# A change to a kernel

A Trainium2 kernel in raw Bass. Each change is traced through the code before it is run; then its result is given, and at the end why.

## The inputs

From the reference program:

~~~python
D_MODEL = 1024
BATCH = 1
SEQ = 512
DEPTH = 2
MLA_HEADS = 8
MLA_NOPE = 64
MLA_ROPE = 32
MLA_V = 64
MLA_Q_RANK = 768
MLA_KV_RANK = 256
DSA_HEADS = 4
DSA_DIM = 64
IDX_HEADS = 8
IDX_DIM = 32
DSA_TOPK_MAX = 256
RET_HEADS = 4
RET_DK = 64
RET_DV = 64
RET_CHUNK = 128
D_FF = 4 * D_MODEL
ROPE_THETA = 10000.0
EPS = 1e-6
Q_BLOCK = 128
MIX_WIDTH = MLA_HEADS * MLA_V + DSA_HEADS * DSA_DIM + RET_HEADS * RET_DV
MLA_COLS = (MLA_Q_RANK, MLA_KV_RANK, MLA_ROPE)
DSA_COLS = (DSA_HEADS * DSA_DIM, DSA_DIM, DSA_DIM, IDX_HEADS * IDX_DIM, IDX_DIM, IDX_HEADS)
RET_COLS = (RET_HEADS * RET_DK, RET_HEADS * RET_DK, RET_HEADS * RET_DV, RET_HEADS * RET_DV)
SPLITS = MLA_COLS + DSA_COLS + RET_COLS
IN_WIDTH = sum(SPLITS)
HEAD_DIM = 64
N_GDN = 6
N_NSA = 6
N_NSA_KV = 2
NSA_REP = N_NSA // N_NSA_KV
N_SB = 4
D_GDN = N_GDN * HEAD_DIM
D_NSA = N_NSA * HEAD_DIM
D_NSA_KV = N_NSA_KV * HEAD_DIM
D_SB = N_SB * HEAD_DIM
D_MIX = D_GDN + D_NSA + D_SB
GDN_CONV = 4
GDN_CHUNK = 64
def setup_inputs(seed=0):
    out = dict(first_inputs(seed))
    for name, value in second_inputs(seed + 1).items():
        if name != "x":
            out[name + "_2"] = value
    return out
def setup_inputs(seed=0):
    import zlib
    import numpy as np
    out = dict(_drawn_inputs(seed))
    spreads = {}
    factors = {'g_q': 6.91,
     'ln_mix_2': 4.99,
     'gdn_norm_2': 25.567,
     'nsa_pe_k_2': 8.0,
     'nsa_norm_2': 64.0,
     'sb_norm_2': 64.0,
     'ln_ffn_2': 7.472,
     'ln_ple_2': 64.0,
     'ple_norm_2': 185.747,
     'ln_final_2': 169.628,
     'nsa_pe_v_2': 8.0}
    for name, (base, spread) in spreads.items():
        noise = np.random.default_rng([zlib.crc32(name.encode()), seed]).standard_normal(out[name].shape)
        drawn = base * np.exp(spread * noise) if base else spread * noise
        out[name] = jnp.asarray(drawn.astype(out[name].dtype))
    for name, factor in factors.items():
        out[name] = (out[name] * factor).astype(out[name].dtype)
    return out
~~~

## The kernel

This version passes the check below. Parts that the changes do not touch are left out, as marked.

~~~python
import math
from contextlib import ExitStack, contextmanager
import numpy as np
import concourse.bass as bass
from concourse import mybir
from concourse.alu_op_type import AluOpType as ALU
F32 = mybir.dt.float32
F32R = mybir.dt.float32r
I32 = mybir.dt.int32
ACT = mybir.ActivationFunctionType
AX = mybir.AxisListType
P = 128
SEQ = 512
TT = SEQ // P
DM = 1024
# ... lines 16 to 19 left out
BANK = 512
# ... lines 21 to 43 left out
GDN_H, NSA_H, NSA_G, SB_H = 6, 6, 2, 4
# ... lines 45 to 69 left out
def chunks_of(rows, cols, width=512, deep=4, row0=0, col0=0):
# ... lines 71 to 81 left out
B_WEIGHTS = [
# ... lines 83 to 87 left out
    ("w_up", chunks_of(DM, B_HALF)), ("w_up", chunks_of(DM, B_HALF, col0=D_FF2)),
    ("w_down", chunks_of(B_HALF, DM)),
    ("w_up", chunks_of(DM, B_HALF, col0=B_HALF)), ("w_up", chunks_of(DM, B_HALF, col0=D_FF2 + B_HALF)),
    ("w_down", chunks_of(B_HALF, DM, row0=B_HALF // P)),
    ("w_ple", chunks_of(D_PLE, DM)), ("w_ple_gate", chunks_of(DM, DM)),
# ... lines 93 to 96 left out
def tensor(nc, name, shape, dt, **where):
    NAMES[name] = NAMES.get(name, 0) + 1
    return nc.sbuf_tensor(name if NAMES[name] == 1 else f"{name}_{NAMES[name]}", shape, dt, **where)
class Steps:
    def __init__(self, engine, sem):
        self.engine, self.sem, self.count = engine, sem, 0
    def __call__(self, instruction):
# ... lines 104 to 109 stand in the diff
        self.n_stage = 0
# ... lines 111 to 117 stand in the diff
    def sb(self, name, shape, dt=F32):
        return self.ctx.enter_context(tensor(self.nc, name, shape, dt))
    @contextmanager
    def stage(self, name, *signals):
# ... lines 122 to 129 stand in the diff
            nc.release_semaphore(s)
        self.old = sems
# ... lines 132 to 134 left out
        for _ in range(n):
            self.nc.tensor.transpose(self.ps[:, bank, 0:P], self.ident, self.ident)
    def plan_loads(self, drams):
        self.queue, self.offsets, self.slots = [], [], []
        for prefix, weights, slot0 in (("a_", A_WEIGHTS, 0), ("b_", B_WEIGHTS, 1)):
            base = len(self.queue) - slot0
            for l in range(DEPTH):
                at = {}
                for name, chunks in weights:
                    for k, kt, n, w in chunks:
                        self.slots.append((len(self.queue) - base) % RING)
# ... lines 146 to 151 left out
    def in_slot(self, i):
        return [j for j in range(i + 1) if self.slots[j] == self.slots[i]]
    def load_up_to(self, sp, end, first=0, slot_read=None):
        for i in range(self.loaded, min(end, self.end)):
            before = self.in_slot(i)[:-1]
            if slot_read is not None and before and before[-1] >= first:
                slot_read(sp, before[-1])
# ... lines 159 to 161 left out
            sp.dma_start(self.ring[:, self.slots[i], 0:kt * w], src).then_inc(self.slot_full[self.slots[i]], 16)
        self.loaded = max(self.loaded, min(end, self.end))
    def chunk(self, i):
        _, (_, kt, _, w), _ = self.queue[i]
# ... lines 166 to 171 stand in the diff
            self.nc.sync.sem_clear(s)
    def layers(self, n):
        for l in range(n):
            with ExitStack() as ctx:
                yield l, ctx
def x_root(c, pool, half, i, meaned, count):
    nc = c.nc
    nc.gpsimd.tensor_scalar(c.x_rstd[:, i], c.x_ssq[:], 1.0 / DM, EPS, ALU.mult, ALU.add).then_inc(meaned, 1)
    pool.wait_ge(meaned, count)
    return nc.gpsimd.tensor_tensor(c.x_rstd[:, i], c.x_rstd[:, i], half[:, 0:TT], ALU.pow)
class SplitWeights:
    def __init__(self, core, ctx, name, n_chunks, hi_made, lo_made, gain=None):
        self.c, self.hi_made, self.lo_made, self.gain = core, hi_made, lo_made, gain or {}
        self.first, self.n = core.used, n_chunks
        self.plan = [q[1] for q in core.queue[self.first:self.first + n_chunks]]
        self.tiles = [0]
        for k, kt, n, w in self.plan:
            self.tiles.append(self.tiles[-1] + kt)
        self.buf = ctx.enter_context(tensor(core.nc, name + "whl", [P, 2, 2, CHUNK], F32R, side="right"))
        core.used += n_chunks
# ... lines 192 to 200 left out
        src, g, row = self.c.chunk(self.first + j), self.gain.get(j), self.plan[j][0]
# ... lines 202 to 210 left out
        src, g, row = self.c.chunk(self.first + j), self.gain.get(j), self.plan[j][0]
# ... lines 212 to 220 left out
    def slot_read(self, sp, i):
        sp.wait_ge(self.lo_made, self.tiles[i - self.first + 1])
    def load(self, sp):
        self.c.load_up_to(sp, self.first + self.n + RING, self.first, self.slot_read)
# ... lines 225 to 231 left out
def norm_transpose(c, name, src, groups, gain, half, hl, load=None):
    nc = c.nc
    G = len(groups)
    with ExitStack() as ctx:
        sb = lambda n, s: ctx.enter_context(tensor(nc, name + n, s, F32))
        xn, junk = sb("xn", [P, TT, DM]), sb("junk", [P, DM])
        ssq, rstd = sb("ssq", [P, TT, G]), sb("rstd", [P, TT, G])
        with c.stage(name, "squares", "mean", "rstd", "rows", "turned", "kept", "arrived") as (
                block, squares, mean, rstd_ready, rows, turned, kept, arrived):
            if load is not None:
                @block.sync
                def _(sp):
                    sp.dma_start(*load).then_inc(arrived, 16)
                    sp.wait_ge(arrived, 16)
            @block.scalar
            def _(act):
                n = 0
                for t in range(TT):
                    for g, (a, w) in enumerate(groups):
                        if n:
                            act.wait_ge(squares, n)
                        nc.scalar.activation(junk[:, a:a + w], src[:, t, a:a + w], ACT.Square,
                                             accum_out=ssq[:, t, g:g + 1]).then_inc(squares, 1)
                        n += 1
                for k in range(8):
                    act.wait_ge(turned, k + 1)
                    nc.scalar.activation(hl[:, 0, k, :], c.banks(k), ACT.Copy,
                                         scale=gain[:, k:k + 1]).then_inc(kept, 1)
            @block.gpsimd
            def _(pool):
                for t in range(TT):
                    pool.wait_ge(squares, G * (t + 1))
                    for g, (a, w) in enumerate(groups):
                        nc.gpsimd.tensor_scalar(ssq[:, t, g:g + 1], ssq[:, t, g:g + 1], 1.0 / w, EPS,
                                                ALU.mult, ALU.add).then_inc(mean, 1)
                    pool.wait_ge(mean, G * (t + 1))
                    nc.gpsimd.tensor_tensor(rstd[:, t, :], ssq[:, t, :], half[:, 0:G],
                                            ALU.pow).then_inc(rstd_ready, 1)
# ... lines 270 to 282 left out
            def _(pe):
                for t in range(TT):
                    pe.wait_ge(rows, G * (t + 1))
                    for k in range(8):
                        ins = nc.tensor.transpose(c.ps[:, k, t * P:(t + 1) * P],
                                                  xn[:, t, k * P:(k + 1) * P], c.ident)
                        if t == TT - 1:
                            ins.then_inc(turned, 1)
# ... lines 291 to 307 left out
        def _(sp):
            w.load(sp)
# ... lines 310 to 350 left out
        def _(act):
            made = 0
            for n, parts in enumerate(cols):
                while made < min(parts[-1] + 2, at):
                    w.make_hi(act, made)
                    made += 1
                keep(act, n, True)
        @block.vector
        def _(dve):
            made = 0
            for n, parts in enumerate(cols):
                while made < min(parts[-1] + 2, at):
                    w.make_lo(dve, made)
                    made += 1
                keep(dve, n, False)
class SplitKeys:
    def __init__(self, hi, lo):
        self.hi, self.lo = hi, lo
class QuerySplit:
    def __init__(self, nc, qT, qhl, n):
        self.nc, self.qT, self.qhl, self.n = nc, qT, qhl, n
# ... lines 372 to 375 left out
        r, to = slice(HD * (f % 2), HD * (f % 2 + 1)), slice(HD * (1 - f % 2), HD * (2 - f % 2))
# ... lines 377 to 393 left out
            def _(pool):
                also_pool(pool, made)
# ... lines 396 to 453 left out
        def _(pe):
            for k in range(n):
                for t in range(TT):
                    ins = nc.tensor.transpose(c.ps[:, k, t * P:(t + 1) * P], src(t, k), c.ident)
                ins.then_inc(turned, 1)
        @block.scalar
        def _(act):
            for k in range(n):
                act.wait_ge(turned, k + 1)
                nc.scalar.copy(hl[:, 0, k, :], c.banks(k)).then_inc(his, 1)
        @block.vector
        def _(dve):
            for k in range(n):
                dve.wait_ge(his, k + 1)
                nc.vector.tensor_tensor(hl[:, 1, k, :], c.banks(k), hl[:, 0, k, :].bitcast(F32), ALU.subtract)
# ... lines 469 to 478 left out
            def _(sp):
                w.load(sp)
# ... lines 481 to 543 left out
class TokenSplit:
    def __init__(self, c, hl, src, turned, his, los):
        self.c, self.hl, self.src = c, hl, src
        self.turned, self.his, self.los = turned, his, los
# ... lines 548 to 571 left out
class ResidualNorm:
    def __init__(self, c, w, parts, aT, k0, x, split, sems, free, ready, scaled=None):
        self.c, self.w, self.parts, self.aT, self.k0, self.x, self.split = c, w, parts, aT, k0, x, split
        self.filled, self.added, self.squares, self.meaned, self.rooted, self.rows = sems
        self.free, self.ready = free, ready
        self.k_tiles = sum(w.plan[j][1] for j in parts[0])
        self.ssq, self.rstd, self.junk, self.xn, self.half = scaled or (None,) * 5
    def piece(self, pe, n, j, t):
        w, c = self.w, self.c
        row, kt, _, width = w.plan[j]
# ... lines 582 to 606 left out
        _, _, n0, width = self.w.plan[self.parts[n][0]]
# ... lines 608 to 610 left out
    def square(self, act, n, t):
        act.wait_ge(self.added, n * TT + t + 1)
        if n or t:
            act.wait_ge(self.squares, n * TT + t)
        self.c.nc.scalar.activation(self.junk, self.x[:, t, n * BANK:(n + 1) * BANK], ACT.Square,
                                    accum_out=self.ssq[:, t, n:n + 1]).then_inc(self.squares, 1)
    def mean(self, dve, t):
        dve.wait_ge(self.squares, TT + t + 1)
# ... lines 619 to 625 left out
    def scale(self, dve, t):
# ... lines 627 to 629 left out
        self.c.nc.vector.tensor_scalar(self.xn[:, t % 2, :], self.x[:, t, :], self.rstd[:, t, :],
                                     DM ** 0.5, ALU.mult, ALU.mult).then_inc(self.rows, 1)
# ... lines 632 to 688 left out
    def tensor(self, pe):
        for n, parts in enumerate(self.parts):
            for j in parts:
                for t in range(TT):
                    self.piece(pe, n, j, t)
# ... lines 694 to 704 left out
class Projection:
    def __init__(self, c, w, cols, aT, out, sems, free, ready, rstd=None, bank=None, act_tiles=(0, 2)):
        self.c, self.w, self.cols, self.aT, self.out, self.rstd = c, w, cols, aT, out, rstd
        self.bank = bank or (lambda n, t: (n % 2) * TT + t)
        self.filled, self.act_kept, self.dve_kept = sems
        self.free, self.ready = free, ready
        self.act_tiles = act_tiles
        self.dve_tiles = tuple(t for t in range(TT) if t not in act_tiles)
    def piece(self, pe, n, j, t):
        w, c = self.w, self.c
        row, kt, _, width = w.plan[j]
# ... lines 716 to 767 left out
    sb = sin.unsqueeze(2).broadcast_to(shape)
# ... lines 769 to 781 left out
    def __init__(self, c, rows, qiT, kiT, rel, tmp, score, best, cos, sin, sems):
        self.c, self.rows, self.qiT, self.kiT, self.rel, self.tmp = c, rows, qiT, kiT, rel, tmp
        self.score, self.best, self.cos, self.sin = score, best, cos, sin
        self.roped, self.turned, self.act_kept, self.dve_kept, self.dots, self.rectified, self.summed, self.step = sems
        self.units = [(t, h) for t in range(1, TT) for h in range(IDX_H)]
        self.steps = 0
# ... lines 788 to 851 left out
        for _ in range(n):
# ... lines 853 to 877 left out
def projections_a(c, hl, gains, half, proj, q, kcat, cos32, sin32, scratch, score, best, small_loads):
# ... lines 879 to 884 left out
    junk, tmp = flat[:, 0:DM], flat[:, DM:2 * DM]
# ... lines 886 to 889 left out
    with ExitStack() as ctx:
        sb = lambda n, s: ctx.enter_context(tensor(nc, "ain_" + n, s, F32))
        ssq, rstd = sb("ssq", [P, 3 * TT]), sb("rstd", [P, 3 * TT])
        with c.stage("ain", "hi", "lo", "x_turned", "x_his", "x_los", "squares", "meaned", "rooted", "in_filled",
# ... lines 894 to 966 left out
            def _(sp):
                small_loads(sp, arrived)
                w.load(sp)
                sp.wait_ge(arrived, 32)
# ... lines 971 to 997 left out
            def _(act):
# ... lines 999 to 1009 left out
                for n in range(n_in):
# ... lines 1011 to 1019 left out
                    if n == 3:
                        act.wait_ge(in_dve, 3)
                        for t in range(TT):
                            for g, (a, width) in enumerate(((A_CQ, Q_RANK), (A_CKV, KV_RANK))):
                                act.wait_ge(squares, TT + 2 * t + g)
                                nc.scalar.activation(junk[:, 0:width], proj[:, t, a:a + width], ACT.Square,
                                                     accum_out=ssq[:, TT * (1 + g) + t:TT * (1 + g) + t + 1]
                                                     ).then_inc(squares, 1)
# ... lines 1028 to 1038 left out
            def _(pool):
                pool.wait_ge(squares, TT)
# ... lines 1041 to 1047 left out
                pool.wait_ge(squares, 3 * TT)
# ... lines 1049 to 1104 left out
class DeltaGates:
    def __init__(self, c, zab, rows, half, qkv, g, a, e, ea, norm, sq, sems):
        self.c, self.zab, self.rows, self.half, self.qkv, self.g = c, zab, rows, half, qkv, g
        self.a, self.e, self.ea, self.norm, self.sq = a, e, ea, norm, sq
        (self.logits, self.magnitudes, self.betas, self.decays, self.sums, self.shifted, self.exps, self.squared,
         self.summed, self.powered, self.normed, self.step) = sems
        W = GDN_H * HD
        self.q4, self.k4, self.v4 = (qkv[:, :, i * W:(i + 1) * W].rearrange("p t (h d) -> p t h d", d=HD)
                                     for i in range(3))
# ... lines 1114 to 1207 left out
        sb = lambda n, s: ctx.enter_context(tensor(nc, "bin_" + n, s, F32))
# ... lines 1209 to 1333 left out
            def _(sp):
                small_loads(sp, arrived)
                w.load(sp)
                sp.wait_ge(arrived, 32)
# ... lines 1338 to 1498 left out
class ReluSquared:
    def __init__(self, c, w, j0, i, F, hl, u, r, y, sems, free):
        self.c, self.w, self.j0, self.base, self.F, self.hl = c, w, j0, i * F, F, hl
        self.u, self.r, self.y, self.free, self.n_group = u, r, y, free, i * F // 4
        self.filled, self.relu_done, self.squared, self.his, self.los = sems
    def tensor(self, pe):
        w, c, hl = self.w, self.c, self.hl
# ... lines 1506 to 1547 left out
    def vector(self, dve):
        for g in range(self.F // 4):
# ... lines 1550 to 1558 left out
                if f >= 2:
                    self.low(dve, f - 2)
# ... lines 1561 to 1567 stand in the diff
    with ExitStack() as ctx:
        sb = lambda n, s: ctx.enter_context(tensor(nc, "aff_" + n, s, F32))
        ssq, rstd, junk = sb("ssq", [P, TT, 2]), sb("rstd", [P, TT, 1]), sb("junk", [P, BANK])
        xn = y[:].rearrange("p f s -> p (f s)").rearrange("p (b n) -> p b n", b=2)
        with c.stage("aff", "hi", "lo", "mix_turned", "mix_his", "mix_los", "out_filled", "out_added", "squares",
# ... lines 1573 to 1575 left out
                block, hi_made, lo_made, mix_turned, mix_his, mix_los, out_filled, out_added, squares,
# ... lines 1577 to 1579 left out
            gains = {j: gain for j0 in ups for j in range(j0, j0 + 8)}
            w = SplitWeights(c, ctx, "aff_", 36, hi_made, lo_made, gains)
# ... lines 1582 to 1604 left out
                                lambda pe, n, t, k, i=i: pe.wait_ge(u_los, i * F + k + 1) if n == t == 0 else None)
                    for i in range(2)]
# ... lines 1607 to 1612 stand in the diff
                    mixed.turn(t)
                out.tensor(pe)
                for i in range(2):
                    up[i].tensor(pe)
                    down[i].tensor(pe)
                pe.wait_ge(down1_added, 1)
                c.stay_busy(pe, 0, 40)
            @block.scalar
            def _(act):
# ... lines 1622 to 1624 left out
                w.make_hi(act, 1)
                out.scalar(act)
# ... lines 1627 to 1633 stand in the diff
                    nc.scalar.activation(y[:, 0:2, :].rearrange("p f s -> p (f s)"), x[:, t, :], ACT.Square,
                                         accum_out=c.x_ssq[:, t:t + 1]).then_inc(end_squares, 1)
# ... lines 1636 to 1642 stand in the diff
            def _(dve):
                w.make_lo(dve, 0)
                for t in range(TT):
                    mixed.low(dve, t)
                w.make_lo(dve, 1)
                out.vector(dve)
                for i in range(2):
                    up[i].vector(dve)
                    down[i].vector(dve)
class ConvGate:
    def __init__(self, c, w, j0, i, F, hl, weight, u, acc, silus, sems, free):
        self.c, self.w, self.j0, self.i, self.F, self.hl, self.weight = c, w, j0, i, F, hl, weight
        self.u, self.acc, self.silus, self.free = u, acc, silus, free
        self.filled, self.convolved, self.step, self.silud, self.timed, self.his, self.los = sems
        widths = [w.plan[j][3] // P for j in range(j0, j0 + 12, 2)]
        self.sizes = widths
        self.starts = [sum(widths[:g]) for g in range(len(widths))]
        self.base, self.all = i * F, 2 * i * F
    def tensor(self, pe):
        w, c, hl = self.w, self.c, self.hl
# ... lines 1663 to 1740 left out
class LayerTail:
    def __init__(self, c, w, j_ple, j_gate, x, hl, split, pT, p_sb, ple, gate, tmp, ssq, rstd, junk, half, row,
                 row_dram, sems):
        self.c, self.w, self.j_ple, self.j_gate, self.x, self.hl, self.split = c, w, j_ple, j_gate, x, hl, split
        self.pT, self.p_sb, self.ple, self.gate, self.tmp = pT, p_sb, ple, gate, tmp
        self.ssq, self.rstd, self.junk, self.half, self.row, self.row_dram = ssq, rstd, junk, half, row, row_dram
        (self.p_here, self.p_turned, self.p_his, self.p_los, self.ple_filled, self.ple_kept, self.squares,
         self.meaned, self.rooted, self.normed, self.gate_filled, self.gated, self.product_made, self.done, self.row_here) = sems
# ... lines 1749 to 1823 left out
    def square(self, act, i, src, t):
        if i:
            act.wait_ge(self.squares, i)
        self.c.nc.scalar.activation(self.junk, src[:, t, :], ACT.Square, accum_out=self.ssq[:, i:i + 1]
                                    ).then_inc(self.squares, 1)
# ... lines 1829 to 1837 left out
    def scalar(self, act):
        w = self.w
        for t in range(TT):
            self.keep_ple(act, 0, t)
            if t == 0:
                self.c.nc.scalar.dma_start(self.row, self.row_dram).then_inc(self.row_here, 16)
# ... lines 1844 to 1864 left out
    def square_x(self, act, t):
        act.wait_ge(self.done, TT + t + 1)
        act.wait_ge(self.squares, 2 * TT + t)
        self.c.nc.scalar.activation(self.junk, self.x[:, t, :], ACT.Square, accum_out=self.c.x_ssq[:, t:t + 1]
                                    ).then_inc(self.squares, 1)
    def gpsimd(self, pool):
        pool.wait_ge(self.squares, 2 * TT)
        self.c.nc.gpsimd.tensor_scalar(self.rstd, self.ssq, 1.0 / DM, EPS, ALU.mult, ALU.add).then_inc(self.meaned, 1)
        pool.wait_ge(self.meaned, 1)
        self.c.nc.gpsimd.tensor_tensor(self.rstd, self.rstd, self.half[:, 0:2 * TT], ALU.pow).then_inc(self.rooted, 2)
        pool.wait_ge(self.squares, 3 * TT)
        x_root(self.c, pool, self.half, 0, self.meaned, 2)
    def vector(self, dve):
# ... lines 1878 to 1890 left out
        for n in range(2):
            w.make_lo(dve, self.j_gate + 2 * n + 3) if n == 0 else None
            for t in range(TT):
# ... lines 1894 to 1900 left out
                                        ).then_inc(self.product_made, 1)
                dve.wait_ge(self.product_made, i + 1)
# ... lines 1903 to 1909 stand in the diff
    with ExitStack() as ctx:
        sb = lambda n, s: ctx.enter_context(tensor(nc, "bff_" + n, s, F32))
# ... lines 1912 to 1915 left out
        junk = flat(silus, 4, 2)
        p_sb = flat(silus, 8, 2).rearrange("p (t n) -> p t n", t=TT)
        with c.stage("bff", "hi", "lo", "mix_turned", "mix_his", "mix_los", "out_filled", "out_added", "squares",
# ... lines 1919 to 1923 left out
                block, hi_made, lo_made, mix_turned, mix_his, mix_los, out_filled, out_added, squares,
# ... lines 1925 to 1930 left out
            gains = {j: cols["ln_ffn"] for j0 in ups for j in range(j0, j0 + 12)}
# ... lines 1932 to 1962 left out
            tail = LayerTail(c, w, j_ple, j_gate, x, hl, plain, pT, p_sb, ple, acc, flat(silus, 6, 2).rearrange(
                                 "p (b n) -> p b n", b=2), ssq2[:], rstd2[:], junk, half, ple_row[:], row_dram,
                             (p_here, p_turned, p_his, p_los, ple_filled, ple_kept, squares2, meaned2, rooted2,
                              normed_ple, gate_filled, gated, product_made, done, row_here))
            tail.sums = down[1]
# ... lines 1968 to 1973 stand in the diff
                    mixed.turn(t)
# ... lines 1975 to 2005 left out
            def _(pool):
                out.gpsimd(pool)
                up[0].gpsimd(pool)
                up[1].gpsimd(pool)
                tail.gpsimd(pool)
# ... lines 2011 to 2033 left out
    sb = sin.unsqueeze(2).broadcast_to(shape)
# ... lines 2035 to 2043 left out
class AttentionHead:
    def __init__(self, scores, values, masks, out, gate=None, mask_products=lambda t: None):
        self.scores, self.values, self.masks, self.out, self.gate = scores, values, masks, out, gate
        self.mask_products = mask_products
def softmax_attention(c, name, heads, meanwhile=None, beside=None, ready=None):
# ... lines 2049 to 2051 left out
    with ExitStack() as ctx:
        sb = lambda n, s: ctx.enter_context(tensor(nc, name + n, s, F32))
# ... lines 2054 to 2056 left out
        with c.stage(name, "scores", "maxed", "probs", "turned", "probsT", "outs", "kept", "step", "pool_step",
# ... lines 2058 to 2061 left out
                def _(pool):
                    meanwhile(pool, Steps(pool, pool_step))
# ... lines 2064 to 2132 left out
            def _(act):
                for i in range(U + 3):
                    if i < U:
# ... lines 2136 to 2142 left out
                        nc.scalar.activation(p[:, i % 3, 0:nk], c.ps[:, i % 4, 0:nk], ACT.Exp,
                                             bias=negmax[:, i % 8:i % 8 + 1],
                                             accum_out=rsum[:, h % 4, t:t + 1]).then_inc(probs, 1)
# ... lines 2146 to 2152 left out
def retention(c, name, qT, kT, v, decay, out, gate, g_ret, var, beside, queries):
    nc = c.nc
    with ExitStack() as ctx:
        sb = lambda n, s: ctx.enter_context(tensor(nc, name + n, s, F32))
        inner = sb("inner", [P, RET_H, TT, SEQ])
        sq, warm = sb("sq", [P, RET_H, TT, HD]), sb("warm", [P, 1])
        with c.stage(name, "dots", "inners", "outs", "kept", "step", "squares", "q_his", "q_los") as (
                block, dots, inners, outs, kept, step_sem, squares, q_his, q_los):
# ... lines 2161 to 2191 left out
            def _(dve):
# ... lines 2193 to 2204 left out
                for h in range(RET_H):
                    dve.wait_ge(squares, h + 1)
                    nc.vector.tensor_reduce(var[:, :, h], sq[:, h], AX.X, ALU.add)
            @block.gpsimd
            def _(pool):
                for t in range(TT):
                    nc.gpsimd.tensor_tensor(gate[:, t], gate[:, t], g_ret, ALU.mult)
            @block.scalar
            def _(act):
# ... lines 2214 to 2217 left out
                for h in range(RET_H):
                    act.wait_ge(outs, h + 1)
                    o = c.ps[:, 6 + h % 2, 0:TT * HD].rearrange("p (t d) -> p t d", t=TT)
                    nc.scalar.activation(sq[:, h], o, ACT.Square).then_inc(squares, 1)
# ... lines 2222 to 2229 left out
def head_norm(c, name, src, heads, gain, dst, half, center=False, gate=None, scratch=None):
    nc = c.nc
    shape = [P, TT, heads, HD]
    with ExitStack() as ctx:
        sb = lambda n, s: ctx.enter_context(tensor(nc, name + n, s, F32))
        y, sq = scratch or (sb("y", shape)[:], sb("sq", shape)[:])
        mean, ssq = sb("mean", [P, TT, heads]), sb("ssq", [P, TT, heads])[:]
# ... lines 2237 to 2239 left out
            def _(pool):
                pool.wait_ge(summed, 1)
                nc.gpsimd.tensor_scalar(ssq, ssq, 1.0 / HD, EPS, ALU.mult, ALU.add).then_inc(power, 1)
                pool.wait_ge(power, 1)
                nc.gpsimd.tensor_tensor(
                    ssq, ssq, half[:, 0:1].unsqueeze(2).broadcast_to([P, TT, heads]),
                    ALU.pow).then_inc(rstd, 1)
# ... lines 2247 to 2265 left out
class RotationTables:
    def __init__(self, c, ctx, name, pos_i, inv, cos, sin, sems):
        sb = lambda m, s: ctx.enter_context(tensor(c.nc, name + m, s, F32))
        self.c, self.pos_i, self.inv, self.cos, self.sin = c, pos_i, inv, cos, sin
        self.pos, self.ang, self.k, self.wrap = (sb("pos", [P, TT]), sb("ang", [P, TT, HD // 2]),
                                                 sb("k", [P, TT, HD // 2]), sb("wrap", [P, TT, HD // 2]))
        self.step, self.angles, self.made = sems
# ... lines 2273 to 2303 left out
def conv_gemm(c, name, hl, widths, taps, weight, acc, silu_out, times=None):
# ... lines 2305 to 2310 left out
    with ExitStack() as ctx, c.stage(name, "hi", "lo", "filled", "convolved", "silus", "step", "timed",
# ... lines 2312 to 2315 left out
        def _(sp):
            w.load(sp)
# ... lines 2318 to 2390 left out
        if F < blocks:
            @block.gpsimd
            def _(pool):
                pool.wait_ge(silus, F)
                for f in range(F, blocks):
                    m = f - F
                    pool.wait_ge(convolved, f + 1)
                    nc.gpsimd.tensor_tensor(silu_out(m), silu_out(m), acc[:, f % 4, :],
# ... lines 2399 to 2425 stand in the diff
        self.squared, self.summed, self.powered = sems
        self.shape = list(src.shape)
# ... lines 2428 to 2432 left out
    def weigh(self, dve, t):
        dve.wait_ge(self.summed, 1)
        self.nc.vector.tensor_tensor(self.src[:, t], self.src[:, t], self.gain.broadcast_to([P] + self.shape[2:]),
# ... lines 2436 to 2648 left out
def delta_scan(c, name, g, XT, attnT, qeT, vb, minus_wT, vn, out, z4, half):
# ... lines 2650 to 2656 left out
    with ExitStack() as ctx:
        sb = lambda n, s: ctx.enter_context(tensor(nc, name + n, s, F32))
        S, faded = sb("S", [P, 2, A, P]), sb("faded", [P, A, HD])
        sq, ssq = sb("sq", [P, 2, H, HD]), sb("ssq", [P, TT, H])
        with c.stage(name, "ws", "ws_kept", "news", "news_kept", "outs", "outs_kept", "grown", "states", "cleared",
# ... lines 2662 to 2707 left out
            def _(act):
# ... lines 2709 to 2711 left out
                for t in range(TT):
# ... lines 2713 to 2716 left out
                    nc.scalar.activation(sq[:, t % 2], o, ACT.Square).then_inc(squared, 1)
# ... lines 2718 to 2736 left out
            def _(dve):
# ... lines 2738 to 2742 left out
                for t in range(TT):
# ... lines 2744 to 2749 left out
                    if t == TT - 1:
                        total(t)
                        last = out[:, t]
                        dve.wait_ge(outs_kept, TT)
                        nc.vector.tensor_tensor(last, last, z4[:, t], ALU.mult).then_inc(gated, 1)
# ... lines 2755 to 2776 left out
def turned_and_compressed(c, name, turns, pads, w2, pe_tiles, kv2T, qT, queries, gates, out, mask_product):
# ... lines 2778 to 2783 left out
    first = c.used
# ... lines 2785 to 2789 left out
    with ExitStack() as ctx:
        sb = lambda n, s: ctx.enter_context(tensor(nc, name + n, s, F32))
# ... lines 2792 to 2798 left out
        with c.stage(name, "turned", "act_kept", "dve_kept", "pe_here", "biased", "silus", "small", "small_kept",
# ... lines 2800 to 2816 left out
            def _(pool):
                for at, pad in enumerate([kc[:], vc[:], s[:]] + pads):
                    if at:
                        pool.wait_ge(padded, at)
                    nc.gpsimd.memset(pad, 0.0).then_inc(padded, 1)
            @block.sync
            def _(sp):
                c.load_up_to(sp, first + 2 + RING, first, lambda sp, i: sp.wait_ge(c.chunk_used, i + 1))
# ... lines 2825 to 3026 left out
def stick_breaking(c, name, qT, kT, v, out, other):
# ... lines 3028 to 3030 left out
    with ExitStack() as ctx:
        sb = lambda n, s: ctx.enter_context(tensor(nc, name + n, s, F32))
        e = sb("e", [P, 2, SEQ])
        sp_, A = sb("sp", [P, 2, TT, SEQ]), sb("A", [P, 2, 2, SEQ])
        aT = sb("aT", [P, 2, TT, SEQ])
        z, hide = sb("z", [P, 3, SEQ]), sb("hide", [P, SEQ])
        xo, gain, half = other
# ... lines 3038 to 3206 left out
    first = list(cols)
# ... lines 3208 to 3232 left out
def first_block(c, d, cst, layers=DEPTH):
# ... lines 3234 to 3239 left out
    cos64 = cst("cos64").rearrange("p (t d) -> p t d", t=TT)
    sin64 = cst("sin64").rearrange("p (t d) -> p t d", t=TT)
# ... lines 3242 to 3247 stand in the diff
        g_ret = sb("g_ret", [P, RET_H * RET_D])
        def small_loads(sp, arrived):
            layer = lambda n: d[n][l:l + 1].rearrange("a p n -> p (a n)")
            sp.dma_start(gains[:], layer("a_gains")).then_inc(arrived, 16)
            sp.dma_start(g_ret[:], d["g_ret"][l:l + 1, :].broadcast_to([P, RET_H * RET_D])).then_inc(arrived, 16)
        with ExitStack() as ctx2, ExitStack() as right:
            hl = split_tile(right)
            sb2 = lambda n, s: ctx2.enter_context(tensor(nc, "a_" + n, s, F32))
            mix = sb2("mix", [P, TT, DM])
# ... lines 3257 to 3260 left out
            with ExitStack() as ctx3:
# ... lines 3262 to 3295 left out
            with ExitStack() as ctx3:
# ... lines 3297 to 3325 left out
                sparse = [AttentionHead(lambda t, h=h: [(qbhl[:, h // 2, h % 2, t * P:(t + 1) * P], kbhi[:, 0:(t + 1) * P]),
# ... lines 3327 to 3330 left out
                                        mix[:, :, o_b + h * DSA_D:o_b + (h + 1) * DSA_D],
                                        mask_products=lambda t: (identr[:], search.mask(t) if t else causalr[:]))
                          for h in range(DSA_H)]
                softmax_attention(c, "dsa", sparse,
                                  lambda pool, step: group_norm(nc, pool, step, out4, heads(A_RG, RET_H, RET_D),
# ... lines 3336 to 3347 stand in the diff
        where[n] = (at, at + w)
        at += w
# ... lines 3350 to 3352 left out
B_ROWS, B_NROWS = spans([("a_log", GDN_H), ("dt_bias", GDN_H), ("gdn_norm", HD), ("nsa_norm", HD),
                         ("sb_norm", HD)])
def second_block(c, d, cst, pos_i, layers=DEPTH):
    nc = c.nc
    x = c.x
    split_tile = lambda ctx: ctx.enter_context(tensor(nc, f"b_hl{c.n_stage}", [P, 2, 8, SEQ], F32R, side="right"))
    of = lambda hl: (lambda half, k: hl[:, half, k, :])
# ... lines 3360 to 3365 stand in the diff
        cos, sin = cosb[:], sinb[:]
        for l, ctx in c.layers(layers):
            sb = lambda n, s: ctx.enter_context(tensor(nc, "b_" + n, s, F32))
            cols_t, rows_t = sb("cols", [P, B_NCOLS]), sb("rows", [P, B_NROWS])
            cols = {n: cols_t[:, a:b] for n, (a, b) in B_COLS.items()}
            rows = {n: rows_t[:, a:b] for n, (a, b) in B_ROWS.items()}
            def small_loads(sp, arrived):
                sp.dma_start(cols_t[:], d["b_cols"][l:l + 1].rearrange("a p n -> p (a n)")).then_inc(arrived, 16)
                sp.dma_start(rows_t[:], d["b_rows"][l:l + 1, 0:B_NROWS].broadcast_to([P, B_NROWS])
                             ).then_inc(arrived, 16)
            with ExitStack() as left, ExitStack() as right:
                mix = left.enter_context(tensor(nc, "b_mix", [P, TT, DM], F32))
                with ExitStack() as mid:
# ... lines 3379 to 3381 left out
                    with ExitStack() as inner:
                        proj = inner.enter_context(tensor(nc, "b_proj", [P, TT, B_ATT], F32))
                        hl = split_tile(right)
                        with tensor(nc, "b_sT", [P, 4, SEQ], F32) as sT:
                            projections_b(c, hl, cols, rows, half, proj, zab, qkv, g, sT, mix, cos, sin, pos_i, small_loads,
                                          c.x_rstd[:, 0 if l else 1])
# ... lines 3388 to 3393 stand in the diff
                with ExitStack() as last:
                    sb1 = lambda n, s, dt=F32: last.enter_context(tensor(nc, "b_" + n, s, dt))
# ... lines 3396 to 3398 left out
                with ExitStack() as last:
                    sb1 = lambda n, s, dt=F32: last.enter_context(tensor(nc, "b_" + n, s, dt))
                    sb1("shift2", [P, 8])
                    ple, ple_row = sb1("ple", [P, TT, DM]), sb1("ple_row", [P, DM])
                    sb1("under_acc", [P, 2 * F * SEQ - (TT + 1) * DM + 4 * SEQ])
                    pT = sb1("pT", [P, 2, D_PLE // P, SEQ], F32R)
                    sb1("under_silus", [P, F * SEQ - 2 * D_PLE // P * SEQ])
# ... lines 3406 to 3412 stand in the diff
    o_n = GDN_H * HD
    o_s = o_n + NSA_H * HD
    gates = proj[:, :, B_GATE:B_GATE + 3 * NSA_H]
    out_n = mix[:, :, o_n:o_n + NSA_H * HD].rearrange("p t (h d) -> p t h d", d=HD)
    out_s = mix[:, :, o_s:o_s + SB_H * HD].rearrange("p t (h d) -> p t h d", d=HD)
    with ExitStack() as ctx:
        sb = lambda n, s: ctx.enter_context(tensor(nc, "b_" + n, s, F32))
        sqT, skT = sb("sqT", [P, SB_H // 2, SEQ]), sb("skT", [P, SB_H // 2, SEQ])
        with ExitStack() as ctx1:
# ... lines 3422 to 3457 left out
def gated_delta(c, mix, zab, qkv, g, rows, half):
# ... lines 3459 to 3463 left out
    with ExitStack() as ctx:
        sb = lambda n, s: ctx.enter_context(tensor(nc, "b_" + n, s, F32))
# ... lines 3466 to 3473 left out
        for src, dst in ((qkv[:, :, W:2 * W], kT), (qkv[:, :, 0:W], qT), (g["kb"], kbT), (g["qe"], qeT)):
# ... lines 3475 to 3496 left out
        with ExitStack() as ctx1:
            sb1 = lambda n, s: ctx1.enter_context(tensor(nc, "b_" + n, s, F32))
            sq, ssq = sb1("sbsq", [P, TT, SB_H, HD])[:], sb1("sbssq", [P, TT, SB_H])[:]
            delta_inverse(c, "dinv", g, kT, kbT, qT, LT, attnT, dec, half_X, half_XT, XT,
                          packed(hT[:, 0:2, :], 4), packed(hT[:, 2:6, :], 8),
                          lambda sems: HeadNorm(nc, out_s, rows["sb_norm"].unsqueeze(1), half, sq, ssq, sems), z4,
# ... lines 3503 to 3505 left out
def program(nc, d, out):
    ctx = ExitStack()
    (_, where_a), (_, where_b) = shape_constants()
    width = lambda w: max(b for _, b in w.values())
    with ctx:
        c = Core(nc, ctx)
        pos = c.sb("pos_i", [P, TT], I32)
        for which, where in (("a", where_a), ("b", where_b)):
            with nc.sbuf_tensor("const_" + which, [P, width(where)], F32) as ct:
# ... lines 3515 to 3518 left out
                    def _(sp):
                        sp.dma_start(ct[:], d["const_" + which]).then_inc(arrived, 16)
                        if which == "a":
                            sp.dma_start(c.x[:], d["x"]).then_inc(arrived, 16)
                        else:
                            sp.dma_start(pos[:], d["positions"]).then_inc(arrived, 16)
                        sp.wait_ge(arrived, 32)
# ... lines 3526 to 3529 left out
                gain = c.ring[:, 0, 0:DM]
                with c.stage("final_" + which, "arrived") as (block, arrived):
                    @block.sync
                    def _(sp):
                        i = "ab".index(which)
                        sp.dma_start(gain, d["finals"][i:i + 1, :].broadcast_to([P, DM])).then_inc(arrived, 16)
                        sp.wait_ge(arrived, 16)
# ... lines 3537 to 3539 left out
            def _(sp):
                sp.dma_start(out.rearrange("(t p) n -> p t n", p=P), c.x[:]).then_inc(stored, 16)
                sp.wait_ge(stored, 16)
# ... lines 3543 to 3553 left out
    (const_a, _), (const_b, _) = shape_constants()
# ... lines 3555 to 3590 left out
~~~

## The check

Each version is built for the chip and then run in the instruction-level simulator with its race detector on. The run must end, and the outputs must be finite and agree with the reference within bounds. A version can fail by a data race, a semaphore race, a deadlock, NaN or inf, wrong values, a read of memory that it has not written, or a refusal by the build. The simulator fills memory that was never written with NaN and refuses most reads of bytes that still belong to an earlier tile. The race detector takes semaphore waits and drains, with what follows from them, as order. Queue order serves between TensorE's matmuls and transposes, except in the row-tile case below; on another engine it does not order a compute instruction's write after an earlier compute instruction's read, whatever the distance. It also counts as data races, when nothing orders them, two engines on one PSUM bank and 32-partition quadrant, reads included; two matmuls from different row tiles of one tiling mode into one bank and quadrant; and two Pool instructions in which different Q7 cores both read or both write the same 16 partitions, the cores being counted from each operand's start partition. A wait on an engine's compute instruction covers its earlier compute instructions. Most reads of SBUF or PSUM bytes last written under another tensor's name are refused, padding included.

## Change 1, to the kernel above

~~~diff
--- before.py
+++ after.py
@@ -104,6 +104,12 @@
         self.count += 1
         instruction.then_inc(self.sem, 1)
         self.engine.wait_ge(self.sem, self.count)
+PASSED = ("load_a", "final_a", "load_b", "final_b", "store")
+class SyncAlone:
+    def __init__(self, nc):
+        self.nc = nc
+    def sync(self, body):
+        body(self.nc.sync)
 class Core:
     def __init__(self, nc, ctx):
         self.nc, self.ctx, self.old = nc, ctx, []
@@ -111,7 +117,10 @@
         self.ps = ctx.enter_context(nc.psum_tensor("ps", [P, 8, BANK], F32))
         self.x = self.sb("x", [P, TT, DM])
         self.x_ssq = self.sb("x_ssq", [P, TT])
-        self.x_rstd = self.sb("x_rstd", [P, 2, TT])
+        self.x_rstd, self.half = self.sb("x_rstd", [P, 2, TT]), self.sb("half", [P, TT])
+        nc.gpsimd.memset(self.half[:], -0.5)
+        self.gain_here = ctx.enter_context(nc.semaphore("gain_here"))
+        self.passed = []
         self.ring = self.sb("ring", [P, RING, CHUNK])
         self.slot_full = [ctx.enter_context(nc.semaphore(f"slot{i}_full")) for i in range(RING)]
         self.chunk_used = ctx.enter_context(nc.semaphore("chunk_used"))
@@ -122,8 +131,16 @@
         nc = self.nc
         self.n_stage += 1
         sems = [nc.alloc_semaphore(name=f"{name}{self.n_stage}_{s}") for s in signals]
-        with nc.Block() as block:
-            yield (block, *sems)
+        if name in PASSED:
+            yield (SyncAlone(nc), *sems)
+            self.passed += sems
+            if name != "store":
+                return
+            sems = [self.gain_here]
+        else:
+            with nc.Block() as block:
+                yield (block, *sems)
+        sems, self.passed = sems + self.passed, []
         for s in sems:
             nc.sync.sem_clear(s)
         for s in self.old:
@@ -166,6 +183,12 @@
         return self.ring[:, self.slots[i], 0:kt * w].rearrange("p (k n) -> p k n", n=w)
     def wait_chunk(self, engine, i):
         engine.wait_ge(self.slot_full[self.slots[i]], 16 * len(self.in_slot(i)))
+    def load_gain(self, drams, i):
+        self.gain = self.ring[:, 0, DM:2 * DM]
+        def load(sp, w):
+            w.slot_read(sp, [j for j in range(w.first, w.first + w.n) if self.slots[j] == 0][-1])
+            sp.dma_start(self.gain, drams["finals"][i:i + 1, :].broadcast_to([P, DM])).then_inc(self.gain_here, 16)
+        return load
     def all_used(self):
         assert self.used == self.loaded == len(self.queue)
         for s in self.slot_full + [self.chunk_used]:
@@ -1561,7 +1584,7 @@
             self.w.make_lo(dve, j + 3)
         self.low(dve, self.F - 2)
         self.low(dve, self.F - 1)
-def out_and_feed_forward(c, mix, hl, gain, half, u, r, y, last):
+def out_and_feed_forward(c, mix, hl, gain, half, u, r, y, load_final):
     nc = c.nc
     x = c.x
     F = A_HALF // P
@@ -1607,6 +1630,8 @@
             @block.sync
             def _(sp):
                 w.load(sp)
+                if load_final:
+                    load_final(sp, w)
             @block.tensor
             def _(pe):
                 for t in range(TT):
@@ -1627,7 +1652,7 @@
                 for i in range(2):
                     up[i].scalar(act)
                     down[i].scalar(act)
-                for t in range(TT if last else 0):
+                for t in range(TT if load_final else 0):
                     act.wait_ge(down1_added, TT + t + 1)
                     if t:
                         act.wait_ge(end_squares, t)
@@ -1636,7 +1661,7 @@
             @block.gpsimd
             def _(pool):
                 out.gpsimd(pool)
-                if last:
+                if load_final:
                     pool.wait_ge(end_squares, TT)
                     x_root(c, pool, half, 0, end_mean, 1)
             @block.vector
@@ -1903,7 +1928,7 @@
                 nc.vector.tensor_tensor(self.x[:, t, cols], self.x[:, t, cols], self.tmp[:, i % 2, :], ALU.add
                                         ).then_inc(self.done, 1)
 def out_and_conv_feed_forward(c, mix, hl, cols, rows, half, p_dram, u, acc, silus, ple, pT, ple_row,
-                              row_dram):
+                              row_dram, load_final):
     nc = c.nc
     x = c.x
     F = B_HALF // P
@@ -1968,6 +1993,8 @@
             @block.sync
             def _(sp):
                 w.load(sp)
+                if load_final:
+                    load_final(sp, w)
             @block.tensor
             def _(pe):
                 for t in range(TT):
@@ -2399,27 +2426,25 @@
                                             ALU.mult).then_inc(timed, 1)
 def rows_norm(c, name, src, gain, half, out):
     nc = c.nc
-    with ExitStack() as ctx:
-        junk = ctx.enter_context(tensor(nc, name + "junk", [P, DM], F32))
-        with c.stage(name, "squares", "mean", "rows") as (block, squares, mean, rows):
-            @block.vector
-            def _(dve):
-                for t in range(TT):
-                    nc.vector.scalar_tensor_tensor(out=out[:, t, :], in0=src[:, t, :], scalar=c.x_rstd[:, 0, t:t + 1],
-                                                   in1=gain, op0=ALU.mult, op1=ALU.mult).then_inc(rows, 1)
-            if name == "finala":
-                @block.scalar
-                def _(act):
-                    for t in range(TT):
-                        act.wait_ge(rows, t + 1)
-                        if t:
-                            act.wait_ge(squares, t)
-                        nc.scalar.activation(junk[:], out[:, t, :], ACT.Square, accum_out=c.x_ssq[:, t:t + 1]
-                                             ).then_inc(squares, 1)
-                @block.gpsimd
-                def _(pool):
-                    pool.wait_ge(squares, TT)
-                    x_root(c, pool, half, 1, mean, 1)
+    n = 1 if name == "finala" else 2
+    squares, mean, rows = (nc.alloc_semaphore(name=f"{name}_{s}") for s in ("squares", "mean", "rows"))
+    with tensor(nc, name + "junk", [P, DM], F32) as junk:
+        nc.vector.wait_ge(c.gain_here, 16 * n)
+        for t in range(TT):
+            nc.vector.scalar_tensor_tensor(out=out[:, t, :], in0=src[:, t, :], scalar=c.x_rstd[:, 0, t:t + 1],
+                                           in1=c.gain, op0=ALU.mult, op1=ALU.mult).then_inc(rows, 1)
+        if n == 1:
+            for t in range(TT):
+                nc.scalar.wait_ge(rows, t + 1)
+                if t:
+                    nc.scalar.wait_ge(squares, t)
+                nc.scalar.activation(junk[:], out[:, t, :], ACT.Square, accum_out=c.x_ssq[:, t:t + 1]
+                                     ).then_inc(squares, 1)
+            nc.gpsimd.wait_ge(squares, TT)
+            x_root(c, nc.gpsimd, c.half, 1, mean, 1)
+        else:
+            nc.sync.wait_ge(rows, TT)
+    c.passed += [squares, mean, rows]
 class HeadNorm:
     def __init__(self, nc, src, gain, half, sq, ssq, sems):
         self.nc, self.src, self.gain, self.half, self.sq, self.ssq = nc, src, gain, half, sq, ssq
@@ -3242,6 +3267,9 @@
     decay = cst("decay").rearrange("p (h u) -> p h u", h=RET_H)
     half = cst("half")
     c.plan_loads(d)
+    nc.scalar.wait_ge(c.passed[0], 32)
+    c.load_up_to(nc.scalar, 2)
+    nc.all_engine_barrier()
     for l, ctx in c.layers(layers):
         sb = lambda n, s: ctx.enter_context(tensor(nc, "a_" + n, s, F32))
         gains = sb("gains", [P, 24])
@@ -3336,12 +3364,13 @@
                                                                 var[:], half),
                                   lambda dve, done, i: queries.low(dve, done, i // 4 + 1) if i in (0, 4, 8) else None,
                                   lambda pe, done, h: pe.wait_ge(done, h) if h else None)
+        load_final = c.load_gain(d, 0) if l == layers - 1 else None
         with ExitStack() as right:
             hl = split_tile(right)
             with tensor(nc, "a_shift", [P, 24], F32), \
                     tensor(nc, "a_u", [P, 2, A_HALF // P, SEQ], F32R) as u, \
                     tensor(nc, "a_r", [P, 4, SEQ], F32) as r, tensor(nc, "a_y", [P, 4, SEQ], F32) as y:
-                out_and_feed_forward(c, mix, hl, gains[:, 16:24], half, u, r, y, l == layers - 1)
+                out_and_feed_forward(c, mix, hl, gains[:, 16:24], half, u, r, y, load_final)
 def spans(sizes):
     at, where = 0, {}
     for n, w in sizes:
@@ -3360,6 +3389,7 @@
     c.cst = cst
     half = cst("half")
     c.end = len(c.queue)
+    nc.all_engine_barrier()
     with ExitStack() as ctx0:
         cosb = ctx0.enter_context(tensor(nc, "b_cos", [P, TT, HD // 2], F32))
         sinb = ctx0.enter_context(tensor(nc, "b_sin", [P, TT, HD // 2], F32))
@@ -3388,6 +3418,7 @@
                         right.close()
                         attentions(c, proj, mix, rows, cols, half)
                     gated_delta(c, mix, zab, qkv, g, rows, half)
+                load_final = c.load_gain(d, 1) if l == layers - 1 else None
                 hl = split_tile(right)
                 left.close()
                 F = B_HALF // P
@@ -3406,7 +3437,7 @@
                     out_and_conv_feed_forward(c, mix, hl, cols, rows, half,
                                               d["p"][l:l + 1].rearrange("a p t n -> p (a t) n"),
                                               u, acc, silus, ple, pT, ple_row,
-                                              d["b_rows"][l:l + 1, B_NROWS:].broadcast_to([P, DM]))
+                                              d["b_rows"][l:l + 1, B_NROWS:].broadcast_to([P, DM]), load_final)
         c.all_used()
 def attentions(c, proj, mix, rows, cols, half):
     nc = c.nc
~~~

### Trace

1. The diff, hunk by hunk.
- `PASSED` and `SyncAlone`: five stage names get an object whose `sync(body)` emits straight onto `nc.sync`.
- `Core.__init__`: new tile `half` [P, 4] with a Pool memset to -0.5; semaphore `gain_here`; list `passed`.
- `stage`: no Block for the passed names; their semaphores go to `passed` and are cleared with the next real stage or at "store".
- `load_gain`: gain into `ring[:, 0, DM:2*DM]`, `gain_here` += 16.
- `out_and_feed_forward`, `out_and_conv_feed_forward`: `load_final(sp, w)` after `w.load(sp)`; `last` becomes `load_final`.
- `rows_norm`: no Block; three allocated semaphores; engines used directly.
- `first_block`: ACT waits for `passed[0]`, loads two chunks, then an all-engine barrier. `second_block`: a barrier. Both create `load_final` for the last layer.

2. Stage "load_a". SP issues the constants and x, each += 16 on `arrived`, then waits for 32. The stage appends `arrived` and returns. Is `c.passed[0]` that semaphore? It is the first stage shown in `program`, and `passed` starts empty, so yes. ACT's `wait_ge(c.passed[0], 32)` needs both DMAs in full, 16 + 16. The barrier follows, so PE, DVE and Pool see constants and x only after it.

3. `c.load_up_to(nc.scalar, 2)`. For i = 0 and i = 1, `in_slot(i)[:-1]` is empty and `slot_read` is None. Two DMAs go out, one per slot, each += 16 on its own `slot_full`. A DMA issued from ACT is HWDGE like one from SP. `loaded` becomes 2, so `w.load(sp)` in "ain" starts at i = 2. When slot 0 comes round again, `slot_read` makes SP wait for `lo_made`, which follows the first fill. Increments of one slot's semaphore stay separate. Lines 159 to 161 are left out; the visible DMA is complete.

4. Is any semaphore cleared while a wait on it is open? At the end of "ain", `sems + self.passed` includes load_a's `arrived`; ACT's wait lies before the barrier. At the end of the first real stage of block b, the list adds final_a's `arrived`, finala's three and load_b's `arrived`; all their waits precede `nc.all_engine_barrier()` in `second_block`. Nothing is cleared early.

5. Are reused semaphore numbers zero in `rows_norm`? Released ones come from `self.old`, which were cleared before the aff or bff Block and released after it. The Block lies between SP's clear and the DVE increment. Good.

6. "store". `self.passed += sems` adds `stored`; then `sems = [self.gain_here]`, and everything is cleared. DVE's `wait_ge(c.gain_here, 32)` comes before its four `rows` increments, and SP passed `nc.sync.wait_ge(rows, TT)` with 4. So the clears of `gain_here` and `rows` follow both waits. `squares` and `mean` of finalb are never raised. `stored` and final_b's `arrived` are waited on by SP itself.

7. `load_gain` in block a, last layer. The last j of `w` with slot 0 is taken; SP waits for `lo_made >= tiles[j - first + 1]`, the same test that frees the slot for an ordinary chunk. Could `w.load` already have put a b chunk in slot 0? `plan_loads` passes `slot0 = 1` for b, so its first chunks sit in slots 1 upwards; slot 0 is reached last in the round. The limit `self.end` is set in an omitted line, yet `program` writes `ring[:, 0, 0:DM]` after the block, which would destroy such a chunk. Bounds: a chunk is at least 4 tiles of 512, 2048 columns, and DM:2*DM is 1024:2048. It fits.

8. `program` still loads the gain into `ring[:, 0, 0:DM]` in final_a and final_b. Does that touch the new gain? Columns 0 to 1023 against 1024 to 2047: disjoint. All aff readers of the slot ended before the Block's exit. The next ring write by SP on slot 0 is after the b barrier, so finala's DVE reads of `c.gain` are finished.

9. `gain_here` values. First DMA gives 16, DVE waits for 16 in finala; the second comes in bff and gives 32. The barrier separates the first wait from the second increment. Neither wait can be met by another's partial counts.

10. `rows_norm`, finala by hand. DVE: t = 0 to 3, reads x[t], `x_rstd[:, 0, t]`, gain; writes `out`; `rows` 1..4. `x_rstd[:, 0]` came from Pool in aff, before the Block's end. ACT: t = 0 waits rows 1; t = 1 waits rows 2 and squares 1; t = 3 waits rows 4 and squares 3. That orders the junk rewrites. Pool waits for squares 4, `x_root` writes `x_rstd[:, 1]`, raises mean to 1, waits for 1, then pow. Its last write carries no increment; the barrier in `second_block` is what stands before the bin readers. An engine barrier with a drain orders it; a drain waits for the engine to go idle.

11. `c.half` is a [P, 4] tile, `half[:, 0:TT]` reads 4 columns. The memset is on Pool at the start and many barriers precede its read in finala. -0.5 is the exponent of a reciprocal root. The tile is 16 bytes a partition.

12. Who overlaps `load_b`? After final_a SP issues `ct[:]` for const_b with no wait for DVE, ACT or Pool of finala. Const_a shares those bytes, but its last readers are in the aff Block, since finala now uses `c.half` and not the table. `pos` is its own tile. `junk`, however, is allocated just after const_a, and ACT may still write it while const_b lands. If const_b were wider than const_a, the two would overlap and race.

13. Test of that width. Table a holds cos64 and sin64 over TT tiles, the 32-wide ones, masks and `decay` for RET_H heads; with u near SEQ that alone is 2048 columns. Table b gets its rotation from `RotationTables`, so it needs no sine tables. `shape_constants` is left out, so the widths are not settled on the page; the printed names suggest a is the wider. Tentatively closed.

14. Tiles of block b laid over `junk` are written only in stages after the barrier. For "store", SP's wait on `rows` at 4 covers all four writes of x before the output DMA reads them. `SyncAlone` offers only `sync`; the printed bodies use only that.

15. Deadlock: the added SP wait in aff and bff is on `lo_made`, raised by DVE independently of SP once the chunks are loaded, and those are all issued earlier by `w.load`. No cycle.

16. Weighing. No certain fault was met. The riskiest new access is the const_b DMA beside finala's ACT writes of `junk`, closed only by const_a being at least as wide; if it fails, it is a data race. The next is Pool's `x_rstd[:, 1]`, closed by `nc.all_engine_barrier()` in `second_block`. The forecast is a pass, with a data race as the alternative.

Verdict before the run: it passes the check (chance of passing: 75 in 100).

### Result

The version passed the check.

## Why change 1 passed

A near version failed with a semaphore race:

~~~text
SemaphoreRace: Activation (I-54) waits for semaphore $106 load_a1_arrived >= 16, which can be met by SP (I-50) (incremented it to 16) and also by SP (I-51) (incremented it to 32): on hardware the wait may pass after either.
~~~

From that version to this one:

~~~diff
--- before.py
+++ after.py
@@ -3268,5 +3268,5 @@
     half = cst("half")
     c.plan_loads(d)
-    nc.scalar.wait_ge(c.passed[0], 16)
+    nc.scalar.wait_ge(c.passed[0], 32)
     c.load_up_to(nc.scalar, 2)
     nc.all_engine_barrier()
~~~

The new code runs ACT beside SP with no Block around "load_a". The easy place to break is ACT's wait on a semaphore that two DMAs raise. SP's body issues `sp.dma_start(ct[:], d["const_" + which]).then_inc(arrived, 16)` and then the `c.x[:]` load, also 16, on the same `arrived`. `nc.scalar.wait_ge(c.passed[0], 32)` needs the full sum, so it names both transfers.

The near version waited for 16. Its message says the wait I-54 on `load_a1_arrived` can be met by SP I-50 (to 16) or by SP I-51 (to 32). I-50 and I-51 are the two loads above, the only printed increments of that stage's `arrived`. The check lists a semaphore race as a failure, and the message says what it is here: a wait that either of two increments can meet. The DMA skill page adds a chip reason: two DMAs in flight on one semaphore can mix engine completions, so a partial count says nothing about either.

The clear is safe as well. `sems, self.passed = sems + self.passed, []` runs after the next real Block, and ACT's wait lies before `nc.all_engine_barrier()`.

The trace in hindsight. The forecast was right. Step 2 decided it: both DMAs in full, 16 + 16 = 32; step 4 adds that the clear comes after the wait.



Unsupported words: step 7's "at least 4 tiles of 512" takes `width=512, deep=4`, which are defaults, for a minimum; `CHUNK` is not printed. Its cap through `self.end` is also left out. Step 13 guesses u near SEQ, and the table widths are unprinted. Step 10 assumes a drain in the barrier.

The pass reports no race of const_b's DMA with `junk`, no bad gain slice and no unordered `x_rstd[:, 1]` in the simulated program. It does not show which width or layout made that so. Step 12's possible second fault was not reported.

To carry over. When a Block is removed and another engine is made to wait on a semaphore that several DMAs raise, check that it waits for the full sum of their increments, or that each increment it does not count is ordered after the wait or after the increments it counts, and that the deferred clear comes after that wait.
